# A change to a kernel

A Trainium2 kernel in raw Bass. Each change is traced through the code before it is run; then its result is given, and at the end why.

## The inputs

From the reference program:

~~~python
D_MODEL = 1024
BATCH = 1
SEQ = 256
DEPTH = 2
CTX_LEN = 256
GRID_W = 64
NORM_EPS = 1e-6
POOL_WIDTH = 1024
POOL_WINDOWS = (2, 4, 8, 16)
POOL_GROUP = POOL_WIDTH // len(POOL_WINDOWS)
GLA_HEADS = 4
GLA_DK = 128
GLA_DV = 256
GLA_GATE_RANK = 16
GLA_TAU = 16.0
GLA_CHUNK = 64
MLA_HEADS = 8
MLA_Q_RANK = 384
MLA_KV_RANK = 256
MLA_NOPE = 128
MLA_ROPE = 64
MLA_V = 128
ROPE_BASE = 10000.0
Q_BLOCK = 128
N_BRANCH = 3
BRANCH_WIDTH = 1024
PEER_HEADS = 8
PEER_N_KEYS = 128
PEER_N_EXPERTS = PEER_N_KEYS * PEER_N_KEYS
PEER_TOPK = 16
PEER_QDIM = 256
PEER_HALF = PEER_QDIM // 2
PEER_BLOCK = 128
IN_SPLITS = (POOL_WIDTH, GLA_HEADS * GLA_DK, GLA_HEADS * GLA_DK, GLA_HEADS * GLA_DV, GLA_HEADS * GLA_DV,
             GLA_GATE_RANK, GLA_GATE_RANK, MLA_Q_RANK, MLA_KV_RANK, MLA_ROPE, N_BRANCH * D_MODEL)
IN_COLS = sum(IN_SPLITS)
kernel_name = "hybrid_pool_gla_mla_peer_diffusion_block"
F32 = jnp.float32
_drawn_inputs = setup_inputs
def setup_inputs(seed: int = 0) -> dict:
    key = jax.random.key(seed)
    ks = jax.random.split(key, 32)
    L, D = DEPTH, D_MODEL
    def nrm(k, shape, s):
        return jax.random.normal(k, shape, F32) * s
    return {
        "x": nrm(ks[0], (BATCH, SEQ, D), 1.0),
        "c": nrm(ks[1], (BATCH, D), 1.0),
        "ctx": nrm(ks[2], (BATCH, CTX_LEN, D), 1.0),
        "c_ctx": nrm(ks[3], (D,), 1.0),
        "ada_w": nrm(ks[4], (L, D, 6 * D), 0.5 * D ** -0.5),
        "ada_b": nrm(ks[5], (L, 6 * D), 0.02),
        "norm1_g": 1.0 + nrm(ks[6], (L, D), 0.02),
        "norm2_g": 1.0 + nrm(ks[7], (L, D), 0.02),
        "w_in": nrm(ks[8], (L, D, IN_COLS), D ** -0.5),
        "pool_w": nrm(ks[9], (L, len(POOL_WINDOWS), POOL_GROUP, POOL_GROUP), POOL_GROUP ** -0.5),
        "pool_scale": 1.0 + nrm(ks[10], (L, POOL_WIDTH), 0.1),
        "gla_gate_w": nrm(ks[11], (L, 2, GLA_GATE_RANK, GLA_HEADS * GLA_DK), GLA_GATE_RANK ** -0.5),
        "gla_gate_b": nrm(ks[12], (L, 2, GLA_HEADS * GLA_DK), 0.1),
        "gla_norm_g": 1.0 + nrm(ks[13], (L, GLA_DV), 0.02),
        "mla_q_norm_g": 1.0 + nrm(ks[14], (L, MLA_Q_RANK), 0.02),
        "mla_kv_norm_g": 1.0 + nrm(ks[15], (L, MLA_KV_RANK), 0.02),
        "mla_w_uq": nrm(ks[16], (L, MLA_Q_RANK, MLA_HEADS * (MLA_NOPE + MLA_ROPE)), MLA_Q_RANK ** -0.5),
        "mla_w_ukv": nrm(ks[17], (L, MLA_KV_RANK, MLA_HEADS * (MLA_NOPE + MLA_V)), MLA_KV_RANK ** -0.5),
        "branch_w": nrm(ks[18], (L, N_BRANCH, BRANCH_WIDTH, D), BRANCH_WIDTH ** -0.5),
        "w_out": nrm(ks[19], (L, D, D), D ** -0.5),
        "peer_wq": nrm(ks[20], (L, D, PEER_HEADS * PEER_QDIM), D ** -0.5),
        "peer_keys": nrm(ks[21], (L, 2, PEER_HEADS, PEER_N_KEYS, PEER_HALF), PEER_HALF ** -0.5),
        "peer_u": nrm(ks[22], (L, PEER_N_EXPERTS, D), D ** -0.5),
        "peer_v": nrm(ks[23], (L, PEER_N_EXPERTS, D), 1.0),
        "final_norm_g": 1.0 + nrm(ks[24], (D,), 0.02),
    }
def setup_inputs(seed=0):
    import zlib
    import numpy as np
    out = dict(_drawn_inputs(seed))
    spreads = {}
    factors = {'gla_norm_g': 3.505, 'mla_q_norm_g': 7.115, 'mla_kv_norm_g': 5.375, 'final_norm_g': 2.854}
    for name, (base, spread) in spreads.items():
        noise = np.random.default_rng([zlib.crc32(name.encode()), seed]).standard_normal(out[name].shape)
        drawn = base * np.exp(spread * noise) if base else spread * noise
        out[name] = __import__('jax').numpy.asarray(drawn.astype(out[name].dtype))
    for name, factor in factors.items():
        out[name] = (out[name] * factor).astype(out[name].dtype)
    return out
~~~

## The kernel

This version passes the check below. Parts that the changes do not touch are left out, as marked.

~~~python
from collections import namedtuple
from contextlib import ExitStack
import numpy as np
import concourse.bass as bass
from concourse import mybir
F32 = mybir.dt.float32
U32 = mybir.dt.uint32
ALU = mybir.AluOpType
ACT = mybir.ActivationFunctionType
AX_X = mybir.AxisListType.X
P = 128
DEPTH = 2
D = 1024
DC = D // P
# ... lines 15 to 21 left out
MLA_H, QR, KVR, NOPE, ROPE, MV = 8, 384, 256, 128, 64, 128
ATT_SCALE = float(NOPE + ROPE) ** -0.5
PH, PK, PTOP, PHALF = 8, 128, 16, 128
N_EXP = PK * PK
SETS = 2 * PH
QUAD = 2048
HUGE = 3.0e38
C_TRI, C_ID, C_ONE, C_DUP, C_CS, C_IOTA, C_BLK = 0, 256, 384, 512, 640, 896, 912
# ... lines 30 to 47 left out
FIXED, EXTRA = 3, 4
# ... lines 49 to 53 left out
class Count:
# ... lines 55 to 57 left out
    def mark(self, sem, *keys):
        n = self.total[sem] = self.total.get(sem, 0) + 1
        for k in keys:
            assert k not in self.table, k
            self.table[k] = (sem, n)
        return self.sems[sem], 1
    def at(self, *key):
        if not self.known:
            return next(iter(self.sems.values())), 1
        sem, n = self.known[key]
        return self.sems[sem], n
class Plan:
    def __init__(self):
        self.now, self.free = 0.0, 0.0
        self.asked, self.loads, self.rows, self.taken = [], [], [], 0
    def serve(self):
        for t, landings in sorted(self.asked, key=lambda x: x[0]):
            self.free = max(self.free, t) + PER_LOAD
            landings.append(self.free + LANDS)
        self.asked = []
    def load(self):
        self.asked.append((self.now, self.loads))
    def gather(self):
        self.asked.append((self.now, self.rows))
    def take_load(self):
        if len(self.loads) <= self.taken:
# ... lines 84 to 89 stand in the diff
        return self.rows[J]
    def first_rows(self):
        self.serve()
        for _ in range(RING):
# ... lines 94 to 103 stand in the diff
    placed, full_at = logs["placed"], logs["full"]
    quads_of = logs["quads"]
    ctx = ExitStack()
    with ctx:
# ... lines 108 to 119 left out
        A, B = AB[:, 0:DC, :], AB[:, DC:2 * DC, :]
# ... lines 121 to 128 left out
        scores_of = sb("scores", [P, 2, SETS * PK])
        h2tok = sb("h2tok", [P, 2, D])
        mods = sb("mods", [P, DEPTH, 48, 2])
# ... lines 132 to 146 left out
        KNl = Dr
        state = flat(STV).rearrange("p (d h v) -> p d h v", d=2, h=GLA_H)
# ... lines 149 to 155 stand in the diff
            return lent[:, 1] if n == 0 else VVc
        ps = [ctx.enter_context(nc.psum_tensor(f"bank{n}", [P, 512], F32)) for n in range(BANKS + 2)]
        acc = ps[BANKS:BANKS + 2]
        tri = const[:, C_TRI:C_TRI + 256].rearrange("p (d t) -> p d t", d=2)
        ident = const[:, C_ID:C_ID + P]
        ones = const[:, C_ONE:C_ONE + P]
# ... lines 162 to 207 left out
        eid = sb("eid", [P, 2, PTOP], U32)
        landed = [sem(f"weights{n}_landed") for n in range(FIXED + EXTRA)]
# ... lines 210 to 220 stand in the diff
        def span(s):
            return slice(s * TS, s * TS + TS)
# ... lines 223 to 254 left out
        def _(sp):
# ... lines 256 to 259 left out
            last, loads = {}, {}
            for order, (key, n, slot, done) in enumerate(quads_of):
                if order == 2 * len(MOD_FIRST):
                    sp.dma_start(XT[:, :, span(1)], xT[:, :, span(1)]).then_inc(x_landed, 16)
                if slot in last:
                    sp.wait_ge(*at("full", *last[slot]))
                if n == 3 and slot >= FIXED and loads.get((n, slot)) is None:
                    sp.wait_ge(S["row_used"], 2 * GROUP_ROWS)
# ... lines 268 to 270 left out
                sp.dma_start(slot_of(slot)[0:rows, 0:cols], d["quads"][QUAD_NO[key], 0:rows, 0:cols]).then_inc(
# ... lines 272 to 278 left out
        def _(pe):
            cur = {"q": None, "slots": (), "turn": 0, "next": 0, "limit": 0, "pass": 0, "pace": 0.0}
            uses = [0] * (FIXED + EXTRA)
            plan = Plan()
            def slots(*which):
                cur["slots"], cur["turn"] = which, 0
                for _ in range(len(which) - 1):
                    plan.load()
            def quad(*key, k):
                slot = cur["slots"][cur["turn"] % len(cur["slots"])]
                cur["turn"] += 1
                uses[slot] += 1
                plan.load()
                plan.take_load()
                pe.wait_ge(landed[slot], 16 * uses[slot])
                cur["q"] = len(quad_log)
# ... lines 295 to 300 stand in the diff
                if n >= BANKS:
                    pe.wait_ge(*at("evicted", *job_log[n - BANKS]))
                if cur["q"] is not None and not loose:
                    quad_log[cur["q"]][3] = key
                return ps[n % BANKS]
            def full(ins, *key):
                ins.then_inc(*mark("psum_full", ("full",) + key))
                full_now[key] = plan.now
                plan.now += 0.1 + cur["pace"]
            def mm(out, lhsT, rhs, first, last, **kw):
# ... lines 311 to 313 left out
                plan.now += size * 4 / 2400.0
                return nc.tensor.matmul(out, lhsT, rhs, start=first, stop=last, **kw)
            def row_pair(n):
                for J in (2 * n, 2 * n + 1):
# ... lines 318 to 329 left out
                    x.then_inc(S["row_used"], 1)
# ... lines 331 to 368 left out
            def square_sums(name, n, count, loose=False, b=None, part=None):
                if b is None:
                    b = job(name, n, loose=loose)
                for c in part or range(count):
                    pe.wait_ge(*at("sq", name, n, c))
                    x = mm(b[:, 0:TS], ones, square_of(name, c), c == 0, c == count - 1)
                    keys = [("sqmm", name, n, c)] + ([("full", name, n)] if c == count - 1 else [])
                    x.then_inc(*mark("psum_full", *keys))
# ... lines 377 to 388 left out
            def project_tokens(n, name, q, w, src, nk, width=TS):
                for t in range(2):
                    b = job(name, n, q, t)
# ... lines 392 to 395 left out
            def modulate(i, q):
                b = job("modr", i, q)
                for half in range(2):
                    w = quad(i, "ada", q, half, k=4)
                    quad_log[cur["q"]][3] = ("modh", i, q) if half == 0 else ("modr", i, q)
                    for k in range(4):
                        kk = half * 4 + k
                        for c in range(4):
                            x = nc.tensor.matmul(b[32 * c:32 * c + 32, 0:P], cT[:, kk, :], w[:, k, c * P:c * P + P],
                                                 start=kk == 0, stop=kk == DC - 1)
                    if half == 0:
                        full(x, "modh", i, q)
# ... lines 408 to 422 stand in the diff
                def cumulate(u):
                    dd, t = units[u]
                    pe.wait_ge(*at("gate", n, dd, t))
                    b = job("b", n, u)
# ... lines 427 to 429 left out
                def intra(u):
                    if p.full:
                        pe.wait_ge(*at("gla_ke", n, u))
                        b = job("att", n, u)
# ... lines 434 to 437 left out
                    b = job("kdt", n, u)
                    for h in range(GLA_H):
                        x = nc.tensor.transpose(b[:, h * P:h * P + P], gla_buf(u, GD)[:, h, :], ident)
# ... lines 441 to 497 left out
            def latent_attention(n, s):
# ... lines 499 to 511 left out
                def turn(m):
# ... lines 513 to 542 left out
            def gate_logits(p):
                n, i = p.n, p.i
                w = quad(i, "gate", k=2)
                pe.wait_ge(*at("evicted", "lr", n, 0))
# ... lines 547 to 552 left out
            def mixer(p):
# ... lines 554 to 607 left out
                if p.full:
                    for name in ("qn", "qr"):
                        for q in range(2):
                            w = quad(i, name, q, k=3)
                            pe.wait_ge(*at("qn", n, 2))
# ... lines 613 to 618 left out
                if p.full:
                    for t in range(2):
                        pe.wait_ge(*at("gla_fin", n, t))
                        for g in range(2):
                            b = job("glat", n, t, g, loose=True)
                            for c in range(4):
                                x = nc.tensor.transpose(b[:, c * P:c * P + P],
                                                        Dtok[:, t, (g * 4 + c) * P:(g * 4 + c) * P + P], ident)
                            full(x, "glat", n, t, g)
                w = quad(i, "kn", k=2)
                project(n, "kn", w, [(c, c * P, P) for c in range(MLA_H)], kvd, 2)
                beside(n, "kn")
                cur["q"] = None
            def pool_and_merge(p):
                n, i, s = p.n, p.i, p.s
# ... lines 634 to 639 stand in the diff
                        for t in range(2):
                            pe.wait_ge(*at("evicted", "p", n, c // 2, t))
                    b = job("diff", n, c)
# ... lines 643 to 647 left out
                for c in range(DC):
# ... lines 649 to 652 left out
                    b = job("pool", n, c)
# ... lines 654 to 657 left out
                for cq in range(4):
                    for br, src in enumerate((pool_out(n), gla_of(n), A)):
                        w = quad(i, "gz", br, cq, k=DC)
                        project(n, "gz%d" % br, w, pair_of(cq), h_of(n), DC)
                        w = quad(i, "bw", br, cq, k=DC)
                        if cq == 0 and br == 0:
                            for c in range(DC):
                                pe.wait_ge(*at("evicted", "pool", n, c))
                        if cq == 0 and br == 1:
                            for t in range(2):
                                for g in range(2):
                                    pe.wait_ge(*at("evicted", "glat", n, t, g))
# ... lines 670 to 680 stand in the diff
                        b = square_sums("norm2", n, DC, loose=True, part=(0, 1))
                        breathe()
                    if q == 2:
                        square_sums("norm2", n, DC, b=b, part=(2, 3))
                        breathe()
                square_sums("norm2", n, DC, b=b, part=(4, 5, 6, 7))
                cur["q"] = None
            def key_scores(g, w, t, q):
                b = job("ks", g, t, q)
# ... lines 690 to 696 left out
            def turn_h2(g, t):
                for m in range(2):
                    b = job("ht", g, t, m)
# ... lines 700 to 704 left out
            def queries(p):
# ... lines 706 to 710 left out
                for q in range(8):
# ... lines 712 to 715 left out
                    if q % 2:
# ... lines 717 to 719 left out
                        if q == 1 and 2 * g * UNITS in LEADS:
                            plan.first_rows()
# ... lines 722 to 727 left out
            for p in PASSES:
                n = cur["pass"] = p.n
                if n != 1:
                    slots(*range(FIXED + EXTRA) if p.beside is None else range(FIXED))
# ... lines 732 to 739 left out
                if n == 0:
# ... lines 741 to 747 stand in the diff
                    pool_and_merge(p)
                    if n != 1:
                        slots(*range(FIXED))
# ... lines 751 to 756 left out
            for m in range(6):
                rows_until(turns_at(m))
                b = job("turned", m)
                if m >= 4:
                    pe.wait_ge(*at("vec_diag", m - 4))
                for h in range(2):
                    for c in range(4):
                        out = b[h * BLK:(h + 1) * BLK, c * P:(c + 1) * P]
                        if m < 4:
                            x = nc.tensor.matmul(out, XT[:, h * 4 + c, 2 * P + m * BLK:2 * P + (m + 1) * BLK], ident, start=True, stop=True)
                        else:
                            x = nc.tensor.matmul(out, ones[:, 0:BLK], vec_diag[:, (m - 4) * DC + h * 4 + c, :], start=True,
# ... lines 769 to 772 left out
        def bank(eng, *key):
            eng.wait_ge(*at("full", *key))
# ... lines 775 to 778 left out
        def _(act):
            cur = {"next": 0, "limit": 0}
            def row_pair(n):
# ... lines 782 to 799 left out
                if J >= 4:
                    act.wait_ge(S["row_used"], J - 2)
# ... lines 802 to 820 left out
            def tile_out(k):
                act.wait_ge(S["row_used"], (k + 1) * TILE_ROWS)
# ... lines 823 to 827 left out
            def rows_before(*key):
                now, when = job_no.get(key, 0), full_at.get(key, 0.0)
# ... lines 830 to 837 left out
            def copy_out(out, b, *key, scale=None):
                x = nc.scalar.activation(out, b, ACT.Copy, scale=1.0 if scale is None else scale)
                x.then_inc(*mark(ACT_EV, ("evicted",) + key))
# ... lines 841 to 855 left out
            def shift(name, p, sh):
                for c in range(DC):
                    act.wait_ge(*at("scaled", name, p.n, c))
                    if p.n == 0 and name == "norm1" and c % 4 == 0:
                        act.wait_ge(*at("evicted", "mod", 0, 2 * SH1 + c // 4))
# ... lines 861 to 873 stand in the diff
            nc.scalar.activation(cT[:, :, 1], vec[:, V_C:V_C + DC], ACT.Silu)
            nc.scalar.activation(cT[:, :, 0], vec[:, V_CC:V_CC + DC], ACT.Silu).then_inc(*mark("act_step", ("cT",)))
# ... lines 876 to 891 left out
            def mixer(p):
                n, i, s = p.n, p.i, p.s
                beside(n, "lr")
# ... lines 895 to 962 left out
                if p.full:
                    for q in range(4):
# ... lines 965 to 978 left out
                        if q == 3:
                            act.wait_ge(*at("qn", n, 2))
# ... lines 981 to 1023 left out
            def latent_attention(n, s):
                nk = 2 + 2 * s
                count = 2 * MLA_H
# ... lines 1027 to 1035 left out
                def turned(m):
# ... lines 1037 to 1040 left out
                    copy_out(probT[h % 2][:, 0:nk, tokl(t)], b[:, 0:nk * P].rearrange("p (k t) -> p k t", k=nk), "pt", n, m)
                expo(0)
                for m in range(count):
                    if m + 1 < count:
                        expo(m + 1)
                    turned(m)
            def pool_and_merge(p):
                n, i, s = p.n, p.i, p.s
# ... lines 1049 to 1054 stand in the diff
                for c in range(DC):
                    b = bank_of("pool", n, c)
                    copy_out(pool_out(n)[:, c, :], b[:, 0:TS], "pool", n, c, scale=V(V_PS + c, 1, i))
                m = 0
                for cq in range(4):
                    for br in range(3):
                        for c in (2 * cq, 2 * cq + 1):
                            b = bank_of("gz%d" % br, n, c)
                            if m >= 8:
                                act.wait_ge(*at("gated", n, m - 8))
# ... lines 1065 to 1070 stand in the diff
                    root("norm1", 1, D, rstd1[:, :])
                squares("norm2", n, range(4), XT, span(s))
# ... lines 1073 to 1075 left out
            def h2_out(g, t):
# ... lines 1077 to 1079 left out
                copy_out(h2tok[:, t, 512:1024], b[:, :], "ht", g, t, 1)
            def queries(p):
# ... lines 1082 to 1085 left out
                for q in range(4):
                    for s in range(4 * q + 1, 4 * q + 4, 2):
                        b = bank_of("pq", g, s)
                        copy_out(pqT[:, s, :], b[:, 0:TS], "pq", g, s)
# ... lines 1090 to 1093 left out
                    copy_out(scores_of[:, 1, q * 512:(q + 1) * 512], b[:, :], "ks", g, 1, q)
# ... lines 1095 to 1097 left out
            for p in PASSES:
# ... lines 1099 to 1101 left out
                if n != 1:
                    squares("norm1", n, range(DC), XT, span(p.s))
# ... lines 1104 to 1110 stand in the diff
                if p.full:
                    latent_attention(n, p.s)
# ... lines 1113 to 1118 left out
            for m in range(6):
                if m < 2:
                    rows_until(turns_at(m) - TURN_EVERY)
                    for c in range(DC):
                        scale = vec[:, V_FG + c:V_FG + c + 1] if m else mods[:, PASSES[3].i, G2 * DC + c, 1:2]
                        x = nc.scalar.activation(vec_diag[:, m * DC + c, :], ident, ACT.Copy, scale=scale)
                    x.then_inc(*mark("act_step", ("vec_diag", m)))
                if m % 2:
                    rows_until(turns_at(m) + TURN_LAG)
                    b = bank(act, "turned", m)
                    copy_out(x_tok[:, m, :] if m < 4 else vec_tok[:, m - 4, :], b[:, :], "turned", m)
# ... lines 1130 to 1137 left out
        def _(dve):
            v = nc.vector
            cur = {"next": 0, "limit": 0}
            def copy_out(out, b, *key):
                v.tensor_copy(out, b).then_inc(*mark(DVE_EV, ("evicted",) + key))
# ... lines 1143 to 1146 left out
            def choose(u, part):
# ... lines 1148 to 1216 left out
                elif part == 15:
# ... lines 1218 to 1220 left out
                    v.tensor_scalar(wts[:, u % 2, :], expd[:, u % 2, :], rec[:, 0:1], None, ALU.mult).then_inc(
# ... lines 1222 to 1248 left out
            def tile_out(k):
                dve.wait_ge(S["row_used"], (k + 1) * TILE_ROWS)
                copy_out(sums(k, 0), acc[0][:, :], "acc", k, 0)
            def last_sum(t):
                k = 2 * GROUPS - 2 + t
                dve.wait_ge(S["row_used"], (k + 1) * TILE_ROWS)
                for g in range(2):
                    v.tensor_tensor(sum_tok[:, 2 * t + g, :], acc[g][:, :], vec_tok[:, 0, :], ALU.mult).then_inc(
                        *mark(DVE_EV, ("evicted", "acc", k, g)))
                for g in range(2):
                    dve.wait_ge(*at("evicted", "acc", k, g))
                    v.tensor_tensor(sum_tok[:, 2 * t + g, :], sum_tok[:, 2 * t + g, :], x_tok[:, 2 * t + g, :], ALU.add).then_inc(
                        *mark("dve_step", ("x2_tok", t, g)))
                for g in range(2):
                    dve.wait_ge(*at("x2_tok", t, g))
                    v.tensor_tensor(out_tok[:, 2 * t + g, :], sum_tok[:, 2 * t + g, :], vec_tok[:, 1, :], ALU.mult).then_inc(
                        *mark("dve_step", ("weighed_tok", t, g)))
            def last_norm(t):
# ... lines 1267 to 1269 left out
                for g in range(2 - t):
                    dve.wait_ge(*at("weighed_tok", t, g))
                    v.tensor_scalar(out_tok[:, 2 * t + g, :], out_tok[:, 2 * t + g, :], rstd_tok[:, t, g:g + 1], None,
                                    ALU.mult).then_inc(*mark("dve_step", ("final", t, g)))
# ... lines 1274 to 1288 left out
            def rows_before(*key):
                now, when = job_no.get(key, 0), full_at.get(key, 0.0)
                while cur["next"] < cur["limit"] and cur["next"] in placed:
                    n = cur["next"]
                    deep = 2 if n % TILE_PAIRS == 3 else 3
                    if placed[n][0] > now and not (placed[n][1] <= when and reached(n, now, deep)):
                        break
                    rows_until(n + 1)
            def bank_of(*key):
                rows_before(*key)
                return bank(dve, *key)
# ... lines 1300 to 1304 left out
            v.memset(eps, EPS).then_inc(*mark("dve_step", ("eps",)))
# ... lines 1306 to 1315 stand in the diff
                    if q == 2 * sc + 1:
                        dve.wait_ge(*at("evicted", "mod", n, q))
                        v.scalar_tensor_tensor(out=amod[:, n, m, :, :], in0=mods[:, n, sc * DC:sc * DC + DC, :], scalar=1.0,
                                               in1=V(vg, DC, n).unsqueeze(2).to_broadcast([P, DC, 2]),
# ... lines 1320 to 1327 stand in the diff
                                           scalar=amod[:, p.i, m, c, p.s:p.s + 1], in1=rstd,
                                           op0=ALU.mult, op1=ALU.mult).then_inc(
                        *mark("dve_step", ("scaled", name, p.n, c)))
            def turn(out, x, s):
                if s:
                    return v.tensor_tensor(out, x, cs, ALU.mult)
                return v.tensor_scalar(out, x, upper, None, ALU.mult)
# ... lines 1335 to 1345 left out
            def mixer(p):
# ... lines 1347 to 1370 left out
                def scale_keys(u):
# ... lines 1372 to 1374 left out
                    if p.full:
                        v.tensor_tensor(gla_buf(u, GQ), gla_buf(u, GQ), A[:, 0:4, tokl(t)], ALU.mult)
                        v.tensor_tensor(gla_buf(u, GK), gla_buf(u, GK), A[:, 4:8, tokl(t)], ALU.mult).then_inc(
                            *mark("dve_step", ("gla_ke", n, u)))
                    dve.wait_ge(*at("ekd", n, u))
                    v.tensor_tensor(gla_buf(u, GD), gla_buf(u, GD), A[:, 4:8, tokl(t)], ALU.mult).then_inc(
# ... lines 1381 to 1389 left out
                def mask(u):
# ... lines 1391 to 1398 left out
                    v.tensor_tensor(ga, ga, tri[:, dd, :].unsqueeze(1).to_broadcast([P, GLA_H, P]), ALU.mult).then_inc(
# ... lines 1400 to 1420 left out
                def sum_out(u):
# ... lines 1422 to 1424 left out
                    for g in range(2):
                        b = bank_of("o", n, u, g)
                        o = tokens_of(gla_of(n))[:, t, g * 512:g * 512 + 512]
                        keys = [("evicted", "o", n, u, g)]
                        if t in seen:
# ... lines 1430 to 1433 left out
                            v.tensor_tensor(o, o, b[:, :], ALU.add).then_inc(*mark(DVE_EV, *keys))
                        else:
                            if g:
                                keys.append(("o_first", n, t))
                            v.tensor_copy(o, b[:, :]).then_inc(*mark(DVE_EV, *keys))
                    seen.add(t)
                scale_keys(1)
                for u in range(len(units) + 1):
# ... lines 1442 to 1453 left out
                    if u == 3:
                        b = bank_of("kr", n, 0)
                        turn(KR[:, span(s)], b[:, 0:TS], s).then_inc(*mark(DVE_EV, ("evicted", "kr", n, 0)))
                def norm_kv():
                    inverse("kvn", n, scr[:, 2, 0:TS])
                    for c in range(2):
                        v.scalar_tensor_tensor(out=kvd[:, c, :], in0=kvd[:, c, :], scalar=V(V_KVG + c, 1, i),
                                               in1=scr[:, 2, 0:TS], op0=ALU.mult, op1=ALU.mult).then_inc(
                            *mark("dve_step", ("kvn_", n, c)))
                if p.full:
                    for q in range(4):
                        beside(n, "r%d" % q)
                        if q == 2:
                            inverse("qn_", n, scr[:, 2, 0:TS])
                            for c in range(3):
                                v.scalar_tensor_tensor(out=qd[:, c, :], in0=qd[:, c, :], scalar=V(V_QG + c, 1, i),
                                                       in1=scr[:, 2, 0:TS], op0=ALU.mult, op1=ALU.mult).then_inc(
# ... lines 1471 to 1487 left out
                    for h in range(MLA_H):
                        b = bank_of("qr", n, h)
                        turn(B[:, h, :], b[:, 0:TS], s).then_inc(*mark(DVE_EV, ("evicted", "qr", n, h)))
# ... lines 1491 to 1502 left out
            def latent_attention(n, s):
                nk = (2 + 2 * s) * P
                au = att_units()
                def maxima(m):
# ... lines 1507 to 1512 left out
                    v.tensor_scalar(small[:, 16 + m % 2:17 + m % 2], small[:, 18 + m % 2:19 + m % 2], -ATT_SCALE, None,
                                    ALU.mult).then_inc(*mark("dve_step", ("negmax", n, m)))
                def normal(m):
# ... lines 1516 to 1519 left out
                    v.tensor_scalar(prob[:, m % 2, 0:nk], prob[:, m % 2, 0:nk], small[:, 22 + m % 2:23 + m % 2], None,
                                    ALU.mult).then_inc(*mark("dve_step", ("prob", n, m)))
                def att_out(h):
                    b = bank_of("ao", n, h)
                    copy_out(A[:, h, :], b[:, 0:TS], "ao", n, h)
# ... lines 1525 to 1532 left out
            def pool_and_merge(p):
                n, i, s = p.n, p.i, p.s
# ... lines 1535 to 1540 stand in the diff
                m = 0
                for cq in range(4):
                    for br in range(3):
                        for c in (2 * cq, 2 * cq + 1):
                            b = bank_of("bw%d" % br, n, c)
                            dve.wait_ge(*at("evicted", "gz%d" % br, n, c))
                            o = B[:, c, :]
                            gate = gate_buf(n)[:, m % 8, :]
                            if br == 0:
                                v.tensor_tensor(o, gate, b[:, 0:TS], ALU.mult).then_inc(
                                    *mark(DVE_EV, ("gated", n, m), ("evicted", "bw0", n, c)))
                            else:
                                tt = merge_tmp[:, m % 2, :]
                                v.tensor_tensor(tt, gate, b[:, 0:TS], ALU.mult).then_inc(
                                    *mark(DVE_EV, ("gated", n, m)))
                                dve.wait_ge(*at("gated", n, m))
# ... lines 1557 to 1562 stand in the diff
                        inverse("norm1", 1, rstd1[:, :])
                        scale_rows("norm1", 0, PASSES[1], rstd1[:, :])
                    b = bank_of("y", n, c)
                    v.scalar_tensor_tensor(out=XT[:, c, span(s)], in0=b[:, 0:TS],
# ... lines 1567 to 1572 stand in the diff
                    dve.wait_ge(*at("full", "yt", 2 * g - 2 + t, 1))
                copy_out(h2tok[:, t, 0:512], b[:, :], "ht", g, t, 0)
            def queries(p):
# ... lines 1576 to 1579 left out
                for q in range(4):
                    for s in range(4 * q, 4 * q + 4, 2):
                        b = bank_of("pq", g, s)
                        copy_out(pqT[:, s, :], b[:, 0:TS], "pq", g, s)
                    b = bank_of("ks", g, 0, q)
                    copy_out(scores_of[:, 0, q * 512:(q + 1) * 512], b[:, :], "ks", g, 0, q)
# ... lines 1586 to 1588 left out
            for p in PASSES:
                n = p.n
                if p.beside is not None:
                    cur["limit"] = rows_beside(p)
                if n != 1:
# ... lines 1594 to 1606 stand in the diff
                    pool_and_merge(p)
                    queries(p)
# ... lines 1609 to 1613 left out
            for m in range(0, 6, 2):
                rows_until(turns_at(m) + TURN_LAG)
                b = bank(dve, "turned", m)
                copy_out(x_tok[:, m, :] if m < 4 else vec_tok[:, m - 4, :], b[:, :], "turned", m)
            rows_until(first_pair(GROUPS))
            last_sum(1)
# ... lines 1620 to 1625 stand in the diff
                    pool.wait_ge(*at("x1", GROUP_PASS[u // (2 * UNITS)], DC - 1))
                if j == 0:
                    pool.wait_ge(*at("topk", u, "eids"))
                if J >= RING:
                    pool.wait_ge(S["row_used"], J - RING + 1)
# ... lines 1631 to 1633 left out
        logs["jobs"], logs["quads"], logs["placed"], logs["full"] = job_log, quad_log, placed_now, full_now
LEADS = (0, 2 * UNITS, 2 * 2 * UNITS)
def quad_list():
    names = [(("band",), P, 8 * TS)]
    for i in range(DEPTH):
        for q in range(12):
            for half in range(2):
                names.append(((i, "ada", q, half), P, QUAD))
        names += [((i, "lr"), P, DC * 2 * RANK), ((i, "gate"), 2 * RANK + 1, 2 * GLA_H * DK)]
        for name, count in (("p", 4), ("q", 2), ("k", 2), ("v", 4), ("r", 4), ("wo", 4), ("wq", 8)):
            names += [((i, name, q), P, QUAD) for q in range(count)]
        names += [((i, name), P, QUAD) for name in ("qd", "qdkr", "kvd", "kn", "vv", "pool")]
        names += [((i, name, q), P, 3 * 512) for name in ("qn", "qr") for q in range(2)]
# ... lines 1647 to 1651 left out
def constants():
# ... lines 1653 to 1660 left out
    half = ROPE // 2
# ... lines 1662 to 1664 left out
    for part, coord in enumerate((t // GRID_W, t % GRID_W)):
# ... lines 1666 to 1681 left out
def layout(a):
# ... lines 1683 to 1699 left out
    for i in range(DEPTH):
# ... lines 1701 to 1703 left out
                put((i, "ada", q, half), tiled(a["ada_w"][i][half * 512:(half + 1) * 512, q * 512:(q + 1) * 512]))
        put((i, "lr"), tiled(w[:, 4096:4128]))
# ... lines 1706 to 1710 left out
        for name, first, count in (("p", 0, 4), ("q", 1024, 2), ("k", 1536, 2), ("v", 2048, 4), ("r", 3072, 4)):
# ... lines 1712 to 1726 left out
            put((i, "qn", q), tiled(uqn[:, q * 512:(q + 1) * 512]))
            put((i, "qr", q), tiled(uqr[:, q * 512:(q + 1) * 512]))
        put((i, "kn"), tiled(ukv[..., :NOPE].reshape(KVR, -1)))
        put((i, "vv"), tiled(ukv[..., NOPE:].reshape(KVR, -1)))
        put((i, "pool"), a["pool_w"][i].reshape(4, 2, P, 256).transpose(2, 0, 1, 3))
        for br in range(3):
# ... lines 1733 to 1736 left out
        keys = a["peer_keys"][i].transpose(3, 1, 0, 2).reshape(PHALF, -1)
# ... lines 1738 to 1746 left out
def kernel(**inputs):
# ... lines 1748 to 1752 left out
    count, logs = None, {"jobs": [], "quads": [], "placed": {}, "full": {}}
    for _ in range(3):
# ... lines 1755 to 1758 left out
        count = Count(count.table if count else None)
# ... lines 1760 to 1763 left out
~~~

## The check

Each version is built for the chip and then run in the instruction-level simulator with its race detector on. The run must end, and the outputs must be finite and agree with the reference within bounds. A version can fail by a data race, a semaphore race, a deadlock, NaN or inf, wrong values, a read of memory that it has not written, or a refusal by the build. The simulator fills memory that was never written with NaN and refuses most reads of bytes that still belong to an earlier tile.

## Change 1, to the kernel above

~~~diff
--- before.py
+++ after.py
@@ -84,6 +84,10 @@
             self.serve()
         self.now = max(self.now, self.loads[self.taken])
         self.taken += 1
+    def pass_load(self):
+        if len(self.loads) <= self.taken:
+            self.serve()
+        self.taken += 1
     def row(self, J):
         if len(self.rows) <= J:
             self.serve()
@@ -94,10 +98,12 @@
             self.asked.append((self.now + LEAD_CHOICE, self.rows))
 MOD_FIRST = [(0, q) for q in (2, 3, 0, 1)]
 MOD_LATER = [(0, q) for q in range(4, 12)] + [(n, q) for n in range(1, DEPTH) for q in range(12)]
-MOD_PLACES = ("lr", "k0", "k1", "q0", "q1", "v0", "v1", "v2", "v3", "gla0", "gla1", "gla2", "gla3", "r0", "r1", "r2",
-              "r3", "qn", "qr", "kn")
-def mod_share(place):
-    return [MOD_LATER[MOD_PLACES.index(place)]] if place in MOD_PLACES else []
+MOD_PLACES = ("k0", "q0", "v0", "v2", "gla0", "gla2", "r0", "r2", "qn", "kn", "p0", "p2", "m0", "m1", "m3", "m4", "m6",
+              "m7", "m8", "m9", "m10", "m11", "y0")
+SUM_LAG, TURN_BACK = 2, 3
+def mod_share(place, lag):
+    k = MOD_PLACES.index(place) - lag if place in MOD_PLACES else -1
+    return [k] if 0 <= k < len(MOD_LATER) else []
 def build(nc, d, cnt, logs):
     mark, at = cnt.mark, cnt.at
     job_no = {k: n for n, k in enumerate(logs["jobs"])}
@@ -149,7 +155,8 @@
         lent = ring[:, 0:2, :].rearrange("p n c -> p (n c)").rearrange("p (b c t) -> p b c t", b=2, c=DC)
         mods_in = scores_of[:, 1, :]
         cT = mods_in[:, 0:256].rearrange("p (c s) -> p c s", c=DC)
-        modrow = mods_in[:, 256:384]
+        modrow = mods_in[:, 256:512].rearrange("p (s c) -> p s c", s=2)
+        mod_parts = scores_of[:, 0, :].rearrange("p (n s c) -> p n s c", n=2, s=2)
         def pool_out(n):
             return lent[:, 0] if n == 0 else KNc
         def gate_buf(n):
@@ -210,11 +217,12 @@
         const_landed, x_landed, stored = (sem(n) for n in ("const_landed", "x_landed", "stored"))
         for n in ("psum_full", "evicted_by_act", "evicted_by_dve", "act_step", "dve_step", "dve_topk",
                   "eids_ready", "shift_ready", "exp_ready", "wts_ready", "dot_done", "act_gelu", "diag_ready",
-                  "row_used"):
+                  "row_used", "mod_part"):
             sem(n)
         S = cnt.sems
         gathered = [sem(f"gathered{n}") for n in range(RING)]
         quad_log, job_log, placed_now, full_now = [], [], {}, {}
+        ada_at = {}
         block = ctx.enter_context(nc.Block())
         def slot_of(n):
             return weights[:, n, :] if n < FIXED else ring[:, n - FIXED + 2, :]
@@ -295,6 +303,15 @@
                 quad_log.append([key, cur["pass"], slot, None])
                 rows, cols = QUAD_SHAPE[key]
                 return slot_of(slot)[0:rows, 0:cols].rearrange("p (k c) -> p k c", k=k)
+            def lend(k, half, *done):
+                key = (MOD_LATER[k][0], "ada", MOD_LATER[k][1], half)
+                slot = cur["slots"][cur["turn"] % len(cur["slots"])]
+                cur["turn"] += 1
+                uses[slot] += 1
+                plan.load()
+                plan.pass_load()
+                ada_at[k, half] = slot, uses[slot]
+                quad_log.append([key, cur["pass"], slot, done])
             def job(*key, loose=False):
                 n = len(job_log)
                 job_log.append(key)
@@ -408,15 +425,32 @@
                 plan.now += 2.0
                 full(x, "modr", i, q)
                 cur["q"] = None
-            def turn_mod(i, q):
+            def turn_mod(i, q, streams):
                 pe.wait_ge(*at("evicted", "modr", i, q))
-                b = job("mod", i, q)
-                full(nc.tensor.transpose(b[:, 0:P], modrow, ident), "mod", i, q)
+                b = job("mod", i, q, loose=streams == 2)
+                for s in range(streams):
+                    x = nc.tensor.transpose(b[:, s * P:(s + 1) * P], modrow[:, s, :], ident)
+                full(x, "mod", i, q)
+            def sum_mod(k):
+                i, q = MOD_LATER[k]
+                b = job("modr", i, q, loose=True)
+                pe.wait_ge(*at("part", k, 0, DC - 1))
+                pe.wait_ge(*at("part", k, 1, DC - 1))
+                for s in range(2):
+                    for c in range(4):
+                        x = nc.tensor.matmul(b[32 * c:32 * c + 32, s * P:(s + 1) * P], ones[:, 0:32],
+                                             mod_parts[:, k % 2, s, c * P:(c + 1) * P], start=True, stop=True)
+                full(x, "modr", i, q)
+                plan.now += 0.7
             def beside(n, place):
                 if n == 0:
-                    for i, q in mod_share(place):
-                        modulate(i, q)
-                        turn_mod(i, q)
+                    for k in mod_share(place, TURN_BACK):
+                        turn_mod(*MOD_LATER[k], 2)
+                    for k in mod_share(place, SUM_LAG):
+                        sum_mod(k)
+                    for k in mod_share(place, 0):
+                        for half in range(2):
+                            lend(k, half, "lent", k, half)
             def linear_attention(p, fillers):
                 n = p.n
                 units = gla_units(p.s)
@@ -634,6 +668,7 @@
                 for q in range(4):
                     w = quad(i, "p", q, k=DC)
                     project_tokens(n, "p", q, w, h_of(n), DC)
+                    beside(n, "p%d" % q)
                 w = quad("band", k=8)
                 for c in range(DC):
                     if c % 2 == 0:
@@ -670,11 +705,13 @@
                         if cq == 0 and br == 2:
                             pe.wait_ge(*at("evicted", "ao", n, MLA_H - 1))
                         project(n, "bw%d" % br, w, pair_of(cq), src, DC)
+                        beside(n, "m%d" % (3 * cq + br))
                 for c in range(DC):
                     pe.wait_ge(*at("evicted", "bw2", n, c))
                 for q in range(4):
                     w = quad(i, "wo", q, k=DC)
                     project(n, "y", w, pair_of(q), B, DC, rows=q == 0)
+                    beside(n, "y%d" % q)
                     if n == 0 and q == 1:
                         square_sums("norm1", 1, DC, loose=True)
                     if q == 1:
@@ -741,7 +778,7 @@
                     pe.wait_ge(*at("cT"))
                     for i, q in MOD_FIRST:
                         modulate(i, q)
-                        turn_mod(i, q)
+                        turn_mod(i, q, 1)
                 mixer(p)
                 if p.full:
                     latent_attention(n, p.s)
@@ -861,13 +898,13 @@
                     nc.scalar.activation(h_of(p.n)[:, c, :], h_of(p.n)[:, c, :], ACT.Identity,
                                          bias=mods[:, p.i, sh * DC + c, p.s:p.s + 1]).then_inc(
                         *mark("act_step", ("h", name, p.n, c)))
-            def row_out(i, q):
+            def row_out(i, q, streams):
                 b = bank_of("modr", i, q)
-                copy_out(modrow, b[:, 0:P], "modr", i, q)
+                copy_out(modrow[:, 0:streams, :], b[:, 0:streams * P].rearrange("p (s c) -> p s c", s=streams), "modr", i, q)
             def beside(n, place):
                 if n == 0:
-                    for i, q in mod_share(place):
-                        row_out(i, q)
+                    for k in mod_share(place, SUM_LAG):
+                        row_out(*MOD_LATER[k], 2)
             act.wait_ge(const_landed, 32)
             act.wait_ge(*at("eps"))
             act.wait_ge(*at("cT0"))
@@ -1049,6 +1086,7 @@
                 for q in range(4):
                     b = bank_of("p", n, q, 1)
                     copy_out(Dtok[:, 1, q * TS:(q + 1) * TS], b[:, 0:TS], "p", n, q, 1)
+                    beside(n, "p%d" % q)
                 for c in range(1, DC, 2):
                     b = bank_of("diff", n, c)
                     copy_out(B[:, c, :], b[:, 0:TS], "diff", n, c)
@@ -1065,6 +1103,7 @@
                             nc.scalar.activation(gate_buf(n)[:, m % 8, :], b[:, 0:TS], ACT.Sigmoid).then_inc(
                                 *mark(ACT_EV, ("evicted", "gz%d" % br, n, c)))
                             m += 1
+                        beside(n, "m%d" % (3 * cq + br))
                 if n == 0:
                     act.wait_ge(x_landed, 32)
                     squares("norm1", 1, range(DC), XT, span(1))
@@ -1104,7 +1143,7 @@
                     root("norm1", n, D, rstd1[:, :])
                 if n == 0:
                     for i, q in MOD_FIRST:
-                        row_out(i, q)
+                        row_out(i, q, 1)
                 if n != 1:
                     shift("norm1", p, SH1)
                 mixer(p)
@@ -1306,10 +1345,13 @@
             v.memset(cT, 0.0).then_inc(*mark("dve_step", ("cT0",)))
             dve.wait_ge(const_landed, 32)
             dve.wait_ge(x_landed, 16)
-            def mod_out(n, q):
+            def mod_out(n, q, streams):
                 b = bank_of("mod", n, q)
-                v.tensor_tensor(mods[:, n, q * 4:q * 4 + 4, :],
-                                b[:, 0:P].rearrange("p (c s) -> p c s", s=32)[:, :, 0:2],
+                if streams == 1:
+                    both = b[:, 0:P].rearrange("p (c s) -> p c s", s=32)[:, :, 0:2]
+                else:
+                    both = b[:, 0:2 * P].rearrange("p (s c x) -> p c s x", s=2, c=4)[:, :, :, 0]
+                v.tensor_tensor(mods[:, n, q * 4:q * 4 + 4, :], both,
                                 V(V_ADAB + q * 4, 4, n).unsqueeze(2).to_broadcast([P, 4, 2]), ALU.add).then_inc(
                     *mark(DVE_EV, ("evicted", "mod", n, q)))
                 for m, (sc, vg) in enumerate(((SC1, V_N1), (SC2, V_N2))):
@@ -1320,8 +1362,8 @@
                                                op0=ALU.add, op1=ALU.mult).then_inc(*mark("dve_step", ("amod", n, m)))
             def beside(n, place):
                 if n == 0:
-                    for i, q in mod_share(place):
-                        mod_out(i, q)
+                    for k in mod_share(place, TURN_BACK):
+                        mod_out(*MOD_LATER[k], 2)
             def scale_rows(name, m, p, rstd):
                 for c in range(DC):
                     v.scalar_tensor_tensor(out=h_of(p.n)[:, c, :], in0=XT[:, c, span(p.s)],
@@ -1535,6 +1577,7 @@
                 for q in range(4):
                     b = bank_of("p", n, q, 0)
                     copy_out(Dtok[:, 0, q * TS:(q + 1) * TS], b[:, 0:TS], "p", n, q, 0)
+                    beside(n, "p%d" % q)
                 for c in range(0, DC, 2):
                     b = bank_of("diff", n, c)
                     copy_out(B[:, c, :], b[:, 0:TS], "diff", n, c)
@@ -1557,6 +1600,7 @@
                                 v.tensor_tensor(o, o, tt, ALU.add).then_inc(
                                     *mark(DVE_EV, ("evicted", "bw%d" % br, n, c)))
                             m += 1
+                        beside(n, "m%d" % (3 * cq + br))
                 for c in range(DC):
                     if n == 0 and c == 4:
                         dve.wait_ge(x_landed, 32)
@@ -1567,6 +1611,8 @@
                                            scalar=mods[:, i, G1 * DC + c, s:s + 1], in1=XT[:, c, span(s)],
                                            op0=ALU.mult, op1=ALU.add).then_inc(
                         *mark(DVE_EV, ("evicted", "y", n, c), ("x1", n, c)))
+                    if c % 2:
+                        beside(n, "y%d" % (c // 2))
             def h2_out(g, t):
                 b = bank_of("ht", g, t, 0)
                 if g:
@@ -1594,13 +1640,13 @@
                     inverse("norm1", n, rstd1[:, :])
                 if n == 0:
                     for i, q in MOD_FIRST[:2]:
-                        mod_out(i, q)
+                        mod_out(i, q, 1)
                     dve.wait_ge(*at("amod", 0, 0))
                 if n != 1:
                     scale_rows("norm1", 0, p, rstd1[:, :])
                 if n == 0:
                     for i, q in MOD_FIRST[2:]:
-                        mod_out(i, q)
+                        mod_out(i, q, 1)
                 mixer(p)
                 if p.full:
                     latent_attention(n, p.s)
@@ -1620,6 +1666,27 @@
             last_norm(1)
         @block.gpsimd
         def _(pool):
+            g = nc.gpsimd
+            pool.wait_ge(*at("cT"))
+            for k, (i, q) in enumerate(MOD_LATER):
+                part = mod_parts[:, k % 2]
+                if k >= 2:
+                    pool.wait_ge(*at("full", "modr", *MOD_LATER[k - 2]))
+                for half in range(2):
+                    slot, count = ada_at[k, half]
+                    pool.wait_ge(landed[slot], 16 * count)
+                    w = slot_of(slot).rearrange("p (k c) -> p k c", k=4)
+                    for kk in range(4):
+                        c = half * 4 + kk
+                        for s in range(2):
+                            keys = [("part", k, s, c)] + ([("full", "lent", k, half)] if kk == 3 and s else [])
+                            if c == 0:
+                                x = g.tensor_scalar(part[:, s, :], w[:, kk, :], cT[:, c, s:s + 1], None, ALU.mult)
+                            else:
+                                pool.wait_ge(*at("part", k, s, c - 1))
+                                x = g.scalar_tensor_tensor(out=part[:, s, :], in0=w[:, kk, :], scalar=cT[:, c, s:s + 1],
+                                                           in1=part[:, s, :], op0=ALU.mult, op1=ALU.add)
+                            x.then_inc(*mark("mod_part", *keys))
             for J in range(GROUPS * GROUP_ROWS):
                 u, j = divmod(J, PTOP)
                 if u in LEADS and j == 0:
~~~

### Trace

**Step 1. Hunks in order.**
- `pass_load`: takes a planned load without moving `now`.
- `MOD_PLACES`, `SUM_LAG, TURN_BACK`, `mod_share(place, lag)`: place index minus lag gives k.
- `modrow` becomes columns 256:512 of `scores_of[:, 1]`, seen as [P, 2, 128]; `mod_parts` views `scores_of[:, 0]` as [P, 2, 2, 512].
- New semaphore `mod_part`; new dict `ada_at`.
- `lend`: logs a quad for the Pool engine without touching `cur["q"]`.
- `turn_mod(…, streams)`, `sum_mod`, `beside` on PE; new places p, m, y.
- `row_out` and `beside` on Act, with p and m.
- `mod_out` and `beside` on DVE, with p, m and y.
- - GpSimd: 20 × 16 multiply or multiply-add instructions before the gathers.

**Step 2. Are the counts right?** `MOD_LATER` has 8 + 12 = 20 entries. `MOD_PLACES` has k0 q0 v0 v2 (4), gla0 gla2 (6), r0 r2 (8), qn kn (10), p0 p2 (12), ten m places (22), y0 (23). Lend uses indices 0..19, sum 2..21 (m11), turn 3..22 (y0). Act has no y call, and none is needed: 22 − 2 = 20 is rejected by `k < len(MOD_LATER)`. DVE calls `beside(n, "y0")` at c = 1, where PE has finished `project` for q = 0. All 20 complete.

**Step 3. Arithmetic.** The ada quad holds [p, 4, 512], with rows half·512 + k·128 + p. The Pool uses `c = half * 4 + kk` with `cT[:, c, s:s+1]`, as `modulate` used `cT[:, kk, :]`. At c = 0 `tensor_scalar` overwrites the part; c = 1..7 add. `sum_mod` multiplies by `ones[:, 0:32]`, so partition 32c+x, column s·128+j, holds the sum for output c·128+j, stream s. Is `ones` 1.0? `square_sums` uses it as a plain sum and `root` is given D separately, so 1.0 is consistent. The transposes give b[j, s·128 + 32c + x], and `"p (s c x) -> p c s x"` with x = 0 gives [P, 4, 2], the shape of the `mods` slice. For streams = 1, `row_out` fills `modrow[:, 0, :]` and the old [c, 32] view takes s = 0, 1. Values agree.

**Step 4. PSUM use.** Each `sum_mod` matmul writes 32 partitions at 32c and 128 columns, all `start=True, stop=True`. The Trainium skill's PSUM page says a `first_mm` clears bits, not data, so the second stream's start leaves the first stream's columns readable. Nothing accumulates. Total width is 256 of 512 fp32. DVE reads one PSUM input in `mod_out`, which is allowed. The Pool touches only SBUF.

**Step 5. Is `mod_parts` overwritten while PE reads it?** For k = 0, 1 the two halves are free. For k = 2 the Pool waits `at("full", "modr", *MOD_LATER[0])`, incremented by the last matmul of `sum_mod(0)`; k = 19 waits for k = 17. The reader waits for `("part", k, 0, 7)` and `("part", k, 1, 7)`. Within a part, each c waits for `("part", k, s, c - 1)`, so read-after-write on Pool is explicit, as the skill's GPSIMD page demands between cores. Every part is written at c = 0 before it is read.

**Step 6. Is the one `modrow` safe?** At index 5, PE runs `turn_mod` for k = 2, then `sum_mod(3)`. Act's `row_out` for k = 3 waits for `full modr` of 3, a `psum_full` increment after k = 2's transposes. Matmuls complete in program order by the TensorE page, so the read is over. `turn_mod` waits for `evicted modr`, which Act wrote at the preceding place. The first trip, row 0 at index 2, follows MOD_FIRST's transposes likewise.

**Step 7. Slot handover.** `lend` raises `uses[slot]` and records the count, and the Pool waits for `16 * count`. SP reloads that slot only after `at("full", *last[slot])`, here `("full", "lent", k, half)`, marked when `kk == 3 and s`, the last read of that half; the s = 0 read precedes it and its increment is earlier on the same semaphore. The next PE user waits for the next multiple of 16. `QUAD` = 2048 splits as 4 × 512, and the ring width is 2048 by the `lent` view (two slots for 2·8·256).
Is `ada_at` filled first? PE's function stands before the Pool's, and the list logs read at the end of the build need the functions run by then; block internals are not printed.

**Step 8. Credit of the previous quad.** `modulate` used to leave `cur["q"] = None`; `lend` does not. A non-loose job between a place and the next `quad()` would now, where `cur["q"]` is still set, be credited to the last PE quad, so its slot would free later. Could that be a cycle? The credit stops at the next `quad()`, so that quad's load waits only for jobs PE issued earlier. `turn_mod` and `sum_mod` pass loose, so no extra credit comes from them. A lend reaching that slot would need seven turns without a PE quad, more than three consecutive places; the places are interleaved with quads as far as printed.

**Step 9. Deadlock through the Pool.** Pool k needs `sum_mod(k-2)`, issued at place k before `lend(k)`. Its load queues behind earlier loads whose slots may need lent k−1, which needs sum k−3 at place k−1. All edges point backwards. Bank order: a place makes a mod job for DVE then a modr job for Act. At p0, DVE takes p(…,0) then mod, Act p(…,1) then row; at m places Act takes gz then row, DVE bw then mod. PE's order matches each. The old places had two jobs as well, so held banks see no longer span there. At y0 the extra job comes before the norm2 bank is taken at q = 1.

**Step 10. Are modulations ready for their readers?** G1 of layer 0 is q 4, 5, k = 0, 1, evicted by DVE at v2 and gla0, long before y. SC2 of layer 0 (q 8, 9) is evicted at r2 and qn, before norm2. Layer 1's last, k = 19, is done at y0 of pass 0, while layer 1 starts passes later. `amod` waits for its own `evicted mod`.

**Step 11. Reuse of scores and ring.** DVE and Act write `scores_of` in `queries` after `full ks`, issued on PE after every `sum_mod` and `turn_mod`; the sums waited for the Pool's last reads of `cT`. The first gather waits for x1 c = 7, which follows y, which follows sum 19 and so all Pool reads of ring slots. Whether omitted lines 162 to 207 alias `scores_of[:, 0]` earlier cannot be seen.

**Step 12. Operand legality.** Pool inputs are SBUF fp32, 128 partitions from 0, scalar [P, 1] fp32. The Trainium skill does not say whether GpSimd takes `scalar_tensor_tensor`; it names it for VectorE only. That stays open.

**Step 13. Weighing.** No printed line gives a fault. The riskiest new access is the Pool's read of a lent slot against SP's reload, closed by the `("full", "lent", k, half)` mark; the residual risks are the Pool instruction's legality and hidden aliases of the scores. The forecast is a pass.

Verdict before the run: it passes the check (chance of passing: 77 in 100).

### Result

The version was refused by the build.

~~~text
ValueError: I-22148: Engine Pool is invalid for TensorScalarPtr instruction. Must be DVE. A scalar_tensor_tensor runs only on the Vector engine (DVE), and the compiler refuses the program. Use nc.vector.scalar_tensor_tensor
  line 1827, in kernel: build(nc, dram, count, logs)
  line 1667, in build: @block.gpsimd
  line 1687, in _: x = g.scalar_tensor_tensor(out=part[:, s, :], in0=w[:, kk, :], scalar=cT[:, c, s:s + 1],
~~~

## Trying a fix

The build refuses Pool's `x = g.scalar_tensor_tensor(...)`, line 1687 of the message, because that form runs only on DVE. The change introduced this call; step 12 left its legality open. For k = 0, half 0, the c = 0 branch had already built `tensor_scalar` with a [P, 1] scalar for both streams; the message falls on the c = 1 branch. No other printed Pool call uses the refused form. The repair must supply the same product and sum on Pool: `tensor_scalar` into scratch, a wait, then `tensor_tensor` add. Moving the work to DVE would undo the change's aim. Scratch needs 2 × 512 columns: `mods_in` has 2048, of which `cT` and `modrow` take 0:512, so 512:1536 is unused in the printed code. `mod_parts` fills the other half of `scores_of`.

~~~diff
--- before.py
+++ after.py
@@ -157,4 +157,5 @@
         cT = mods_in[:, 0:256].rearrange("p (c s) -> p c s", c=DC)
         modrow = mods_in[:, 256:512].rearrange("p (s c) -> p s c", s=2)
+        mod_prod = mods_in[:, 512:1536].rearrange("p (s c) -> p s c", s=2)
         mod_parts = scores_of[:, 0, :].rearrange("p (n s c) -> p n s c", n=2, s=2)
         def pool_out(n):
@@ -1685,6 +1686,8 @@
                             else:
                                 pool.wait_ge(*at("part", k, s, c - 1))
-                                x = g.scalar_tensor_tensor(out=part[:, s, :], in0=w[:, kk, :], scalar=cT[:, c, s:s + 1],
-                                                           in1=part[:, s, :], op0=ALU.mult, op1=ALU.add)
+                                g.tensor_scalar(mod_prod[:, s, :], w[:, kk, :], cT[:, c, s:s + 1], None, ALU.mult).then_inc(
+                                    *mark("mod_part", ("prod", k, s, c)))
+                                pool.wait_ge(*at("prod", k, s, c))
+                                x = g.tensor_tensor(part[:, s, :], part[:, s, :], mod_prod[:, s, :], ALU.add)
                             x.then_inc(*mark("mod_part", *keys))
             for J in range(GROUPS * GROUP_ROWS):
~~~

Both replacement forms avoid the refused instruction. Each add waits for its product, and the existing wait for the preceding part of that stream also protects the scratch from early reuse. Increments on `mod_part` rise from 320 to 600, with keys following program order. The lent mark stays on the last add, after both slot reads. Remaining risks are a hidden alias of the score columns and a later synchronization or timing-plan fault that the refusal hid. Chance of passing: 77 in 100.

The patched version passed the check.

The run confirms that the build accepts `g.tensor_scalar` and `g.tensor_tensor` on Pool and that the check passes; the patched version was not run on a chip. The patch cures the fault for the check and keeps the sums on Pool, at the price of scratch columns and 280 more Pool instructions. The statement of the try that columns 512:1536 are "unused in the printed code" is false: `queries` later writes them through `scores_of[:, 1, q * 512:(q + 1) * 512]`, after the sums.

## Why change 1 failed

The rule comes from the build's message: the fused multiply and add of `scalar_tensor_tensor` belongs to the Vector engine alone. It is broken 14 times per k, so 280 times over 20 k. Before the change `modulate` formed these sums with matmuls on PE, and the printed part of the Pool block held only waits for the gathers, so the rule was never met there.

On a chip. The build refuses this version, so no program exists and nothing reaches a chip.

The trace in hindsight. Step 12 met the deciding question and left it with "That stays open". Step 13 then said "No printed line gives a fault", named the slot handover as the riskiest access, and counted the legality only as a residual risk. That statement of step 13 is false: the printed line with `g.scalar_tensor_tensor` is itself the fault.

The printed code gave a warning, though not the rule. Every other printed `scalar_tensor_tensor` is issued through `v`, the Vector engine. The skill's GPSIMD page names memset and tensor_copy among its common memory operations, not this one. A new opcode on that engine, issued 14 times per k, should have outweighed the handover.

The recounts in steps 2 and 3 hold. The build stopped before the ordering arguments of steps 5 to 11 could be run. The patched version keeps the lending, the marks and the Pool's place in that order, and its pass showed no second fault.

To carry over. When a change moves arithmetic to GpSimd, check each instruction there against what that engine accepts before tracing semaphores or slots; a scalar_tensor_tensor belongs on the Vector engine only.
